# A change to a kernel

A Trainium2 kernel in Tile for eight cores. Each change is traced through the code before it is run; then its result is given, and at the end why.

## The inputs

From the reference program:

~~~python
D_MODEL = 1024
BATCH = 1
SEQ = 1024
DEPTH = 1
D_CONV_A = D_MODEL
D_CONV_B = D_MODEL
K_SHORT = 3
K_CONF = 31
D_IN = 3 * D_CONV_A + 2 * D_CONV_B + 2 * D_MODEL
N_GROUPS = 4
EXPERTS_PER_GROUP = 8
N_EXPERTS = N_GROUPS * EXPERTS_PER_GROUP
TOP_K = 2
D_EXPERT = D_MODEL // 2
BLOCK_ROWS = 128
RMS_EPS = 1e-6
LN_EPS = 1e-5
kernel_name = "hybrid_shortconv_conformer_hmoe_block"
_drawn_inputs = setup_float32
def setup_float32(seed: int = 0) -> dict:
    key = jax.random.key(0)
    ks = jax.random.split(key, 24)
    D, L = D_MODEL, DEPTH
    def nrm(k, shape, scale):
        return jax.random.normal(k, shape, jnp.float32) * scale
    return {
        "x": nrm(ks[0], (BATCH, SEQ, D), 1.0),
        "c": nrm(ks[1], (BATCH, D), 1.0),
        "w_ada": nrm(ks[2], (L, D, 6 * D), 0.5 * D ** -0.5),
        "b_ada": nrm(ks[3], (L, 6 * D), 0.02),
        "g_norm1": 1.0 + nrm(ks[4], (L, D), 0.05),
        "w_in": nrm(ks[5], (L, D, D_IN), D ** -0.5),
        "conv_a": nrm(ks[6], (L, K_SHORT, D_CONV_A), K_SHORT ** -0.5),
        "w_a_out": nrm(ks[7], (L, D_CONV_A, D), D_CONV_A ** -0.5),
        "conv_b": nrm(ks[8], (L, K_CONF, D_CONV_B), K_CONF ** -0.5),
        "b_conv_b": nrm(ks[9], (L, D_CONV_B), 0.02),
        "ln_conv_g": 1.0 + nrm(ks[10], (L, D_CONV_B), 0.05),
        "ln_conv_b": nrm(ks[11], (L, D_CONV_B), 0.02),
        "w_b_out": nrm(ks[12], (L, D_CONV_B, D), D_CONV_B ** -0.5),
        "w_o": nrm(ks[13], (L, D, D), D ** -0.5),
        "g_norm2": 1.0 + nrm(ks[14], (L, D), 0.05),
        "w_router_g": nrm(ks[15], (L, D, N_GROUPS), D ** -0.5),
        "b_router_g": nrm(ks[16], (L, N_GROUPS), 0.01),
        "w_router_e": nrm(ks[17], (L, D, N_EXPERTS), D ** -0.5),
        "b_router_e": nrm(ks[18], (L, N_EXPERTS), 0.01),
        "w_gate": nrm(ks[19], (L, N_EXPERTS, D, D_EXPERT), D ** -0.5),
        "w_up": nrm(ks[20], (L, N_EXPERTS, D, D_EXPERT), D ** -0.5),
        "w_down": nrm(ks[21], (L, N_EXPERTS, D_EXPERT, D), D_EXPERT ** -0.5),
        "g_final": 1.0 + nrm(ks[22], (D,), 0.05),
    }
def setup_float32(seed=0):
    import zlib
    import numpy as np
    out = dict(_drawn_inputs(seed))
    spreads = {}
    factors = {'b_conv_b': 8.0,
     'ln_conv_g': 6.513,
     'ln_conv_b': 8.0,
     'g_norm2': 3.245,
     'b_router_g': 8.0,
     'b_router_e': 6.962}
    for name, (base, spread) in spreads.items():
        noise = np.random.default_rng([zlib.crc32(name.encode()), seed]).standard_normal(out[name].shape)
        drawn = base * np.exp(spread * noise) if base else spread * noise
        out[name] = __import__('jax').numpy.asarray(drawn.astype(out[name].dtype))
    for name, factor in factors.items():
        out[name] = (out[name] * factor).astype(out[name].dtype)
    return out
def setup_inputs():
    return {k: jnp.asarray(v).astype(jnp.bfloat16) for k, v in setup_float32(0).items()}
~~~

## The kernel

This version passes the check below. Parts that the changes do not touch are left out, as marked.

~~~python
from concourse import mybir
import concourse.bass as bass
from concourse import masks
from concourse.replica_groups import get_cc_xor_peer_info
BF = mybir.dt.bfloat16
F32 = mybir.dt.float32
F16 = mybir.dt.float16
U32 = mybir.dt.uint32
I32 = mybir.dt.int32
ALU = mybir.AluOpType
ACTF = mybir.ActivationFunctionType
RG = [list(range(8))]
ALL = ("core_a", "core_b", "hbm")
class Pinned:
    def __init__(self, tc, engine):
        self.tc, self.engine = tc, engine
    def __getattr__(self, name):
        call = getattr(self.engine, name)
        def pinned(*a, **k):
            ins = call(*a, **k)
            return ins if ins is None else self.tc.keep_in_program_order(ins)
        return pinned
def input_shard_spec():
    return {
        "conv_a": (None, None, ALL),
        "conv_b": (None, None, ALL),
        "b_conv_b": (None, ALL),
        "w_gate": (None, ALL, None, None),
        "w_up": (None, ALL, None, None),
        "w_down": (None, ALL, None, None),
    }
def kernel(tc, ins, outs):
    nc = tc.nc
    with nc.allow_non_contiguous_dma(reason="small vectors"):
        _body(tc, nc, ins, outs)
def _body(tc, nc, ins, outs):
    from contextlib import ExitStack
    es = ExitStack()
    with es:
        cst = es.enter_context(tc.tile_pool(name="cst", bufs=1))
        wp = es.enter_context(tc.tile_pool(name="wp", bufs=6))
        wk = es.enter_context(tc.tile_pool(name="wk", bufs=1))
        ps = es.enter_context(tc.tile_pool(name="ps", bufs=1, space=bass.MemoryType.PSUM))
        dr = es.enter_context(tc.tile_pool(name="dr", bufs=1, space=bass.MemoryType.DRAM))
        def big(name, dt=BF):
            return wp.tile([128, 8192], dt, name=name, tag="s16")
        def t2(name, shape, dt):
            return wk.tile(shape, dt, name=name, tag="t2", bufs=9)
        def t4(name, shape, dt=F32):
            return wk.tile(shape, dt, name=name, tag="t4", bufs=4)
        def t8(name, shape, dt):
            return wk.tile(shape, dt, name=name, tag="t8", bufs=3)
        def bank(dtype=F32):
            n = 512 if dtype == F32 else 1024
            return ps.tile([128, n], dtype, name="bank", tag="bank", bufs=8)
        V, A, T, G = (Pinned(tc, e) for e in (nc.vector, nc.scalar, nc.tensor, nc.gpsimd))
        queue = []
        def dep(a, b):
            tc.add_manual_dep(a.ins, b.ins.name, mybir.DependencyInfo(mybir.DependencyClass.Sync, mybir.DependencyReason.DATA),
                              reason="pace")
        def bulk(out, in_, window=4, after=None):
            d = nc.sync.dma_start(out=out, in_=in_)
            if after is not None:
                dep(d, after)
            if len(queue) >= window:
                dep(d, queue[-window])
            queue.append(d)
            return d
        ug = wk.tile([128, 1056], F16, name="ug")
        nc.vector.memset(ug[:], 0.0)
        def warm(n):
            p = bank()
            for _ in range(n):
                T.matmul(p[:], idb[:], ug[:, 0:512], start=True, stop=True)
        pid = nc.sync.partition_id()
        vecA = cst.tile([16, 128], BF, name="vecA")
# ... lines 77 to 80 left out
        for q in range(2):
            bulk(wada1[:, 4 * q:4 * q + 4, :], w_ada[:, 4 * q:4 * q + 4, bass.ds(pid * 256, 256)])
        bada1 = cst.tile([2, 256], BF, name="bada1")
        nc.vector.memset(bada1[:], 0.0)
        nc.sync.dma_start(out=bada1[0:1, :], in_=ins["b_ada"][:, bass.ds(pid * 256, 256)])
        xr_t = big("xr")
        xr = xr_t[:].rearrange("p (n d) -> p n d", n=8)
        x_v = ins["x"][0].rearrange("(n p) d -> p n d", p=128)
        for n in range(8):
            bulk(xr[:, n, :], x_v[:, n, :])
        B_, C_, X_, U_, V_, GA_, GB_ = range(7)
        win_t = big("win")
        win = win_t[:, 0:7168].rearrange("p (s k c) -> p s k c", k=8, s=7)
        w_in = ins["w_in"][0].rearrange("(k p) (s c) -> p s k c", p=128, s=7)
        cb = cst.tile([8, 512], BF, name="cb")
        nc.vector.memset(cb[:], 0.0)
        cva = cst.tile([20, 128], BF, name="cva")
        def load_win(s):
            bulk(win[:, s, :, :], w_in[:, s, :, bass.ds(pid * 128, 128)])
# ... lines 100 to 111 left out
        bada2 = cst.tile([1, 512], BF, name="bada2")
# ... lines 113 to 117 left out
        id32 = cst.tile([128, 128], F32, name="id32")
        idb = cst.tile([128, 128], BF, name="idb")
# ... lines 120 to 122 left out
        idh = cst.tile([8, 8], F16, name="idh")
        nc.vector.tensor_copy(idh[:], id32[0:8, 0:8])
        onesb = cst.tile([128, 128], BF, name="onesb")
        nc.vector.memset(onesb[:], 1.0)
        mhalf = cst.tile([128, 8], F32, name="mhalf")
        nc.vector.memset(mhalf[:], -0.5)
        ones1 = cst.tile([1, 2], BF, name="ones1")
        nc.vector.memset(ones1[:], 0.0)
        nc.vector.memset(ones1[:, 0:1], 1.0)
        dum = cst.tile([128, 2], F32, name="dum")
# ... lines 133 to 135 left out
        vTa = cst.tile([128, 16], F32, name="vTa")
        V.tensor_copy(vTa[:], pv[:, 0:16])
        g1T = vTa[:, 8:16]
        scf = cst.tile([128, 8], F32, name="scf")
        A.activation(scf[:], vTa[:, 0:8], ACTF.Silu)
        scb = cst.tile([128, 8, 2], F16, name="scb")
# ... lines 142 to 148 left out
        ss = cst.tile([128, 8], F32, name="ss")
        rst = cst.tile([128, 8], F32, name="rst")
        dgx = wk.tile([128, 8, 128], F16, name="dgx", tag="dgx")
        hT_t = big("hT", F16)
        hT = hT_t[:].rearrange("p (k t) -> p k t", k=8)
        def square(n, eng):
            junk = t2("junk", [128, 1024], BF)
            if eng is A:
                A.activation(junk[:], xr[:, n, :], ACTF.Square, accum_out=ss[:, n:n + 1])
            else:
                V.scalar_tensor_tensor(junk[:], xr[:, n, :], 1.0, xr[:, n, :], ALU.mult, ALU.mult, accum_out=ss[:, n:n + 1])
        def rst_of(a, b):
            V.tensor_scalar(rst[:, a:b], ss[:, a:b], 1.0 / 1024, 1e-6, ALU.mult, ALU.add)
            G.tensor_tensor(rst[:, a:b], rst[:, a:b], mhalf[:, a:b], ALU.pow)
        def dg_of(m, eng):
            if eng is A:
                A.activation(dgx[:, m, :], id32[:], ACTF.Copy, scale=rst[:, m:m + 1])
            else:
                V.tensor_scalar(dgx[:, m, :], id32[:], rst[:, m:m + 1], None, ALU.mult)
        square(0, A)
        mod1 = cst.tile([2, 256], F32, name="mod1")
        V.tensor_copy(mod1[:], pm[0:2, 0:256])
        modr = cst.tile([16, 256], F32, name="modr")
# ... lines 172 to 184 left out
        square(5, V)
        def xhat(hf, ns, ks, banks):
            for n in ns:
                for k, p in zip(ks, banks):
                    T.matmul(p[:, n * 128:(n + 1) * 128], xr[:, 4 * hf + n, k * 128:(k + 1) * 128], dgx[:, 4 * hf + n, :], start=True, stop=True)
        def modulate(hf, ks, banks):
            for k, p in zip(ks, banks):
                o = hT[:, k, hf * 512:(hf + 1) * 512]
                if k % 2 == 0:
                    V.tensor_scalar(o, p[:], A1[:, k:k + 1], modT[:, k:k + 1], ALU.mult, ALU.add)
                else:
                    A.activation(o, p[:], ACTF.Identity, bias=modT[:, k:k + 1], scale=A1[:, k:k + 1])
        first = [bank() for _ in range(6)]
# ... lines 198 to 201 left out
        mrow = cst.tile([128, 2, 8, 2], F32, name="mrow")
        V.tensor_copy(mrow[:].rearrange("p j r h -> p (j r h)"), pmT[:, 0:32])
        modT_ = cst.tile([128, 8, 2], F32, name="modT")
        V.tensor_tensor(modT_[:].rearrange("p r j -> p j r"), mrow[:, :, :, 0], mrow[:, :, :, 1], ALU.add)
        modT = modT_[:].rearrange("p r j -> p (r j)")
        A1 = cst.tile([128, 8], F32, name="A1")
# ... lines 208 to 216 left out
        xo = cst.tile([128, 1024], BF, name="xo")
        wa_t, wb_t, wo_t = big("wa"), big("wb"), big("wo")
        wa = wa_t[:].rearrange("p (k f) -> p k f", k=8)
        wb = wb_t[:].rearrange("p (k f) -> p k f", k=8)
        wo = wo_t[:].rearrange("p (k f) -> p k f", k=8)
        for t, nm in ((wa, "w_a_out"), (wb, "w_b_out"), (wo, "w_o")):
            v = ins[nm][0].rearrange("(k p) f -> p k f", p=128)
            for q in range(4):
                bulk(t[:, 2 * q:2 * q + 2, :], v[:, 2 * q:2 * q + 2, :])
        bulk(xo[:], ins["x"][0][bass.ds(pid * 128, 128), :])
        g2b = cst.tile([128, 1024], BF, name="g2b")
        bulk(g2b[:], ins["g_norm2"][:].to_broadcast([128, 1024]))
        wr = cst.tile([128, 8, 36], BF, name="wr")
        bulk(wr[:, :, 0:4], ins["w_router_g"][0].rearrange("(k p) f -> p k f", p=128))
        bulk(wr[:, :, 4:36], ins["w_router_e"][0].rearrange("(k p) f -> p k f", p=128))
        rb = cst.tile([128, 36], BF, name="rb")
        bulk(rb[:, 0:4], ins["b_router_g"][:].to_broadcast([128, 4]))
        bulk(rb[:, 4:36], ins["b_router_e"][:].to_broadcast([128, 32]))
        triu = cst.tile([128, 128], BF, name="triu")
        nc.gpsimd.affine_select(out=triu[:], in_=onesb[:], pattern=[[1, 128]], base=0, channel_multiplier=-1,
                                compare_op=ALU.is_gt, fill=0.0)
        iof = cst.tile([128, 128], F32, name="iof")
        nc.gpsimd.iota(iof[:], pattern=[[1, 128]], base=0, channel_multiplier=0, allow_small_or_imprecise_dtypes=True)
        thr = cst.tile([128, 8], F32, name="thr")
        nc.gpsimd.iota(thr[:], pattern=[[128, 8]], base=128, channel_multiplier=0, allow_small_or_imprecise_dtypes=True)
        iob = cst.tile([128, 128], BF, name="iob")
        nc.gpsimd.tensor_copy(iob[:], iof[:])
        tok = cst.tile([128, 8, 4], F32, name="tok")
        nc.gpsimd.iota(tok[:], pattern=[[128, 8], [0, 4]], base=0, channel_multiplier=1, allow_small_or_imprecise_dtypes=True)
        dump = cst.tile([128, 1], F32, name="dump")
        nc.gpsimd.iota(dump[:], pattern=[[1, 1]], base=1024, channel_multiplier=1, allow_small_or_imprecise_dtypes=True)
        wrf = cst.tile([128, 8, 36], F32, name="wrf")
        nc.gpsimd.tensor_copy(wrf[:], wr[:])
        vals = cst.tile([128, 8, 4, 3], F16, name="vals")
# ... lines 251 to 257 left out
        cvT = cst.tile([128, 52], F32, name="cvT")
        nc.vector.tensor_copy(cvT[:], pc[:, 0:52])
        lng, lnb = cvT[:, 36:44], cvT[:, 44:52]
        mask = cst.tile([128, 32], F32, name="mask")
# ... lines 262 to 265 left out
        Wd = cst.tile([128, 32, 32], BF, name="Wd")
        nc.vector.tensor_tensor(Wd[:], mask[:].unsqueeze(1).to_broadcast([128, 32, 32]),
                                cvT[:, 0:32].unsqueeze(2).to_broadcast([128, 32, 32]), ALU.mult)
        diag = cst.tile([128, 3, 128], BF, name="diag")
        for j in range(3):
            nc.vector.tensor_scalar(diag[:, j, :], idb[:], cvT[:, 32 + j:33 + j], None, ALU.mult)
        def zhalf(s, h, eng=nc.tensor):
            p = bank()
            for k in range(8):
                eng.matmul(p[:], win[:, s, k, :], hT[:, k, h * 512:(h + 1) * 512], start=(k == 0), stop=(k == 7))
            return p
# ... lines 277 to 279 left out
        pa = wk.tile([128, 1026], F16, name="pa")
        nc.vector.memset(pa[:], 0.0)
        snd1 = t4("snd1", [128, 8, 2, 128], F16)
        rcv1 = cst.tile([128, 8, 2, 128], F16, name="rcv1")
        def second_half():
            for q in range(2):
                ks = range(4 * q, 4 * q + 4)
                banks = [bank() for _ in ks]
                xhat(1, range(4), ks, banks)
                modulate(1, ks, banks)
# ... lines 290 to 312 left out
        mod2 = cst.tile([1, 512], F16, name="mod2")
        nc.vector.tensor_tensor(mod2[:], pm2[0:1, :], bada2[:], ALU.add)
        modr2 = cst.tile([8, 512], F16, name="modr2")
# ... lines 316 to 331 left out
        def a2a(dst, src):
            d = dst[:].rearrange("p r a t -> p r (a t)")
            s = src[:].rearrange("p r a t -> p r (a t)")
            with tc.collective(replica_groups=RG, shared_outs=[dst[:]], sems=1) as cc:
                inc = cc.remote_dma_broadcast_einops(d, s, remote_sem=cc.sems[0], rearrange="R p S f -> S p R f")
                cc.wait_inc(cc.sems[0], inc, acquire=[dst[:]])
# ... lines 338 to 340 left out
        def gate(i, h):
            z = zhalf((GA_, GB_)[i], h, T)
            A.activation(snd2[:, 4 * h:4 * h + 4, i, :], z[:].rearrange("p (s t) -> p s t", s=4), ACTF.Tanh, scale=0.5)
# ... lines 344 to 350 left out
        sh2T = cst.tile([128, 32], F16, name="sh2T")
# ... lines 352 to 357 left out
        cr = cst.tile([128, 36], F32, name="cr")
# ... lines 359 to 364 left out
        st = cst.tile([128, 4], F32, name="st")
# ... lines 366 to 370 left out
        ones32 = cst.tile([128, 128], F32, name="ones32")
# ... lines 372 to 376 left out
        part = dr.tile([1152, 1024], BF, name="part")
        zer = wk.tile([128, 1024], BF, name="zer", tag="dgx")
        nc.vector.memset(zer[:], 0.0)
        gu = [None] * 4
        dn = [None] * 4
        def load_gu(e, half, after=None):
            if half == 0:
                t = big("gu")
                gu[e] = [t[:, 4096 * i:4096 * (i + 1)].rearrange("p (k f) -> p k f", k=8) for i in range(2)]
            v = ins[("w_gate", "w_up")[half]][0, e].rearrange("(k p) f -> p k f", p=128)
            for q in range(4):
                bulk(gu[e][half][:, 2 * q:2 * q + 2, :], v[:, 2 * q:2 * q + 2, :], after=after if q == 0 else None)
        def load_dn(e, after=None):
            if e % 2 == 0:
                t = big("dn")
                dn[e:e + 2] = [t[:, 4096 * i:4096 * (i + 1)].rearrange("p (k f) -> p k f", k=4) for i in range(2)]
            v = ins["w_down"][0, e].rearrange("(k p) f -> p k f", p=128)
            for r in range(4):
                bulk(dn[e][:, r:r + 1, :], v[:, r:r + 1, :], after=after if r == 0 else None)
        load_gu(0, 0)
        load_gu(0, 1, usq_done)
# ... lines 398 to 404 left out
        ohs = cst.tile([8, 8, 128], F16, name="ohs")
        nc.vector.tensor_copy(ohs[:], id32[0:8, 0:8].unsqueeze(2).to_broadcast([8, 8, 128]))
        bm = t8("bm", [128, 3, 1024], F16)
        gt1, sh2, gt2 = bm[:, 0, :], bm[:, 1, :], bm[:, 2, :]
        A2 = cst.tile([128, 1024], F32, name="A2")
        def row(j):
            p = bank()
            T.matmul(p[:], ohs[:, j, :], modr2[:], start=True, stop=True)
            return p
        def row_copy(dst, j, scale=1.0):
            for h in range(2):
                A.activation(dst[:, h * 512:(h + 1) * 512], row(j + h)[:], ACTF.Copy, scale=scale)
# ... lines 417 to 450 left out
        x1 = cst.tile([128, 1024], F32, name="x1")
# ... lines 452 to 455 left out
        ss2 = cst.tile([128, 4], F32, name="ss2")
# ... lines 457 to 472 left out
        def rstd(dst, a, b):
            V.tensor_tensor(dst, a, b, ALU.add)
            V.tensor_scalar(dst, dst, 1.0 / 1024, 1e-6, ALU.mult, ALU.add)
            G.tensor_tensor(dst, dst, mhalf[:, 0:1], ALU.pow)
# ... lines 477 to 481 left out
        h2all = dr.tile([1024, 1024], BF, name="h2all")
        lg = cst.tile([128, 40], F32, name="lg")
        V.memset(lg[:], -1e30)
        V.scalar_tensor_tensor(lg[:, 0:4], pl[:, 0:4], ss2[:, 2:3], cr[:, 0:4], ALU.mult, ALU.add)
        le = cst.tile([128, 32], F32, name="le")
        V.scalar_tensor_tensor(le[:], pl[:, 4:36], ss2[:, 2:3], cr[:, 4:36], ALU.mult, ALU.add)
        gm = cst.tile([128, 8], F32, name="gm")
        gi = cst.tile([128, 8], U32, name="gi")
        V.max_with_indices(gm[:], gi[:], lg[:, 0:8])
        r_ = cst.tile([128, 16], F32, name="r_")
        V.tensor_copy(r_[:, 0:1], gi[:, 0:1])
        V.tensor_scalar(r_[:, 1:2], gm[:, 0:1], -1.0, None, ALU.mult)
        ex = cst.tile([128, 4], F32, name="ex")
        A.activation(ex[:], lg[:, 0:4], ACTF.Exp, bias=r_[:, 1:2], accum_out=r_[:, 2:3])
        pen = cst.tile([128, 4], F32, name="pen")
# ... lines 497 to 499 left out
        em = cst.tile([128, 8], F32, name="em")
        ei = cst.tile([128, 8], U32, name="ei")
# ... lines 502 to 509 left out
        w32 = cst.tile([128, 2, 32], F32, name="w32")
        V.tensor_scalar(w32[:, 0, :], iof[:, 0:32], r_[:, 4:5], r_[:, 9:10], ALU.is_equal, ALU.mult)
        V.tensor_scalar(w32[:, 1, :], iof[:, 0:32], r_[:, 5:6], r_[:, 10:11], ALU.is_equal, ALU.mult)
        ws = cst.tile([128, 8, 4], F32, name="ws")
        V.tensor_tensor(ws[:].rearrange("p s e -> p (s e)"), w32[:, 0, :], w32[:, 1, :], ALU.add)
        wl = cst.tile([128, 8, 4], F32, name="wl")
        with tc.collective(replica_groups=RG, shared_outs=[h2all[:], wl[:]], sems=2) as cc:
            inc0 = cc.remote_dma_broadcast_einops(h2all[:], h2b[:], remote_sem=cc.sems[0], repeat="R p f -> S (R p) f")
            inc1 = cc.remote_dma_broadcast_einops(wl[:], ws[:], remote_sem=cc.sems[1], rearrange="R p S e -> S p R e")
            cc.wait_inc(cc.sems[1], inc1, acquire=[wl[:]])
            cc.wait_inc(cc.sems[0], inc0, acquire=[h2all[:]])
        row_copy(gt2, 6)
        sel = cst.tile([128, 8, 4], BF, name="sel")
        got_wl = nc.vector.tensor_scalar(sel[:], wl[:], 0.0, None, ALU.is_gt)
        load_dn(0, got_wl)
        nsel = cst.tile([128, 32], F32, name="nsel")
        nc.vector.tensor_scalar(nsel[:], wl[:].rearrange("p r e -> p (r e)"), 0.0, 4096.0, ALU.is_le, ALU.mult)
        def ranks(flags, n, p):
            nc.tensor.matmul(p[:, 0:8 * n], triu[:], flags[:].rearrange("p r e -> p (r e)"), start=True, stop=False)
            for j in range(7):
                nc.tensor.matmul(p[:, n * (j + 1):8 * n], onesb[:], flags[:, j:j + 1, :].to_broadcast([128, 7 - j, n]), start=False, stop=(j == 6))
            return p
        prk = ranks(sel, 4, bank())
        pcnt = bank()
        for R in range(8):
            nc.tensor.matmul(pcnt[:, 0:4], onesb[:], sel[:, R, :], start=(R == 0), stop=(R == 7))
        rk = cst.tile([128, 8, 4], F32, name="rk")
        nc.vector.tensor_tensor(rk[:].rearrange("p r e -> p (r e)"), prk[:, 0:32], nsel[:], ALU.add)
        rkb = cst.tile([128, 8, 4], BF, name="rkb")
        nc.vector.tensor_copy(rkb[:], rk[:])
        nc.vector.scalar_tensor_tensor(vals[:, :, :, 1], tok[:], -1024.0, rk[:], ALU.add, ALU.subtract)
        nc.vector.tensor_copy(vals[:, :, :, 2], wl[:])
        over = cst.tile([128, 5], F32, name="over")
        V.tensor_scalar(over[:, 0:4], pcnt[:, 0:4], -128.0, 0.0, ALU.add, ALU.max)
        V.tensor_reduce(over[:, 4:5], over[:, 0:4], mybir.AxisListType.X, ALU.add)
        overi = cst.tile([128, 7], I32, name="overi")
        V.memset(overi[:, 5:6], 0)
        V.tensor_copy(overi[:, 0:5], over[:])
        V.tensor_scalar(overi[:, 6:7], over[:, 4:5], 0.0, None, ALU.is_equal)
        gix = cst.tile([128, 4], U32, name="gix")
        six = cst.tile([128, 4], U32, name="six")
        wsl = cst.tile([128, 4], F32, name="wsl")
        xe_t = t8("xe", [128, 4, 1024], BF)
        xes = [xe_t[:, e, :] for e in range(4)]
        def slots(rank, val, ix, xe, n, own=None):
            S, pix = own or (t2("S", [128, 8, 128], BF)[:], bank())
            V.tensor_tensor(S, iob[:].unsqueeze(1).to_broadcast([128, 8, 128]), rank.to_broadcast([128, 8, 128]), ALU.is_equal)
            for R in range(8):
                T.matmul(pix[:, 0:2 + n], S[:, R, :], val(R), start=(R == 0), stop=(R == 7))
            gi_, si_, w_ = ix
            A.copy(gi_, pix[:, 0:1])
            got = nc.gpsimd.indirect_dma_start(out=xe, out_offset=None, in_=h2all[:], in_offset=bass.IndirectOffsetOnAxis(ap=gi_, axis=0))
            A.activation(si_, pix[:, 1:2], ACTF.Identity, bias=dump[:, 0:1])
            A.copy(w_, pix[:, 2:2 + n])
            return got
        engines = [mybir.EngineType.PE, mybir.EngineType.DVE, mybir.EngineType.Activation, mybir.EngineType.Pool, mybir.EngineType.SP]
        for e in range(4):
            if e == 1:
                fits = nc.values_load(overi[0:1, 6:7], engines=engines, min_val=0, max_val=1)
            got = slots(rkb[:, :, e:e + 1], lambda R: vals[:, R, e, :], [t[:, e:e + 1] for t in (gix, six, wsl)], xes[e], 1)
            if e < 3:
                warm(2)
        load_gu(2, 1, got)
        load_dn(1)
        for h in range(2):
# ... lines 575 to 577 left out
        gfb = cst.tile([128, 1024], BF, name="gfb")
        bulk(gfb[:], ins["g_final"].rearrange("(o f) -> o f", o=1).to_broadcast([128, 1024]))
        XT = [t2("xeT", [128, 8, 128], BF) for _ in range(2)]
        SG = [t2("sg", [128, 512], F32) for _ in range(2)]
        HH = [t2("hh", [128, 4, 128], BF) for _ in range(2)]
        YY = [t2("Y", [128, 1024], BF) for _ in range(2)]
        PGU = [[bank(), bank()] for _ in range(2)]
        PY = [bank() for _ in range(3)]
        PF = bank(BF)
        def front(xe, xeT):
            for k in range(8):
                nc.tensor.transpose(PF[:, k * 128:(k + 1) * 128], xe[:, k * 128:(k + 1) * 128], idb[:])
            nc.scalar.copy(xeT, PF[:].rearrange("p (k t) -> p k t", k=8))
        def mid(e, xeT, banks, sg, hh):
            for p, w in zip(banks, gu[e]):
                for j in range(4):
                    c = slice(j * 128, (j + 1) * 128)
                    for k in range(8):
                        nc.tensor.matmul(p[:, c], w[:, k, c], xeT[:, k, :], start=(k == 0), stop=(k == 7))
            nc.scalar.activation(sg, banks[0][:], ACTF.Silu)
            nc.vector.tensor_tensor(hh, banks[1][:].rearrange("p (j t) -> p j t", j=4), sg.rearrange("p (j t) -> p j t", j=4), ALU.mult)
        def down(e, hhT, scale):
            for h in range(2):
                py = PY[turn[0] % 3]
                turn[0] += 1
                for k in range(4):
                    nc.tensor.matmul(py[:], hhT[:, k, :], dn[e][:, k, h * 512:(h + 1) * 512], start=(k == 0), stop=(k == 3))
                scale(py, slice(h * 512, (h + 1) * 512))
        turn = [0]
        def add_rows(Y, ix):
            nc.gpsimd.indirect_dma_start(out=part[:], out_offset=bass.IndirectOffsetOnAxis(ap=ix, axis=0),
                                         in_=Y, in_offset=None, compute_op=ALU.add)
        def first(e):
            front(xes[e], XT[e % 2][:])
        def main(e):
            mid(e, XT[e % 2][:], PGU[e % 2], SG[e % 2][:], HH[e % 2][:])
        def back(e):
            Y = YY[e % 2]
            down(e, HH[e % 2], lambda py, c: nc.vector.scalar_tensor_tensor(Y[:, c], py[:], wsl[:, e:e + 1], gt2[:, c], ALU.mult, ALU.mult))
            add_rows(Y[:], six[:, e:e + 1])
        osel = cst.tile([128, 8, 4], F32, name="osel")
        oany = cst.tile([128, 8, 1], BF, name="oany")
        ork = cst.tile([128, 8, 1], F32, name="ork")
        orkb = cst.tile([128, 8, 1], BF, name="orkb")
        oval = cst.tile([128, 8, 6], F16, name="oval")
        oix, osix = cst.tile([128, 1], U32, name="oix"), cst.tile([128, 1], U32, name="osix")
        ow = cst.tile([128, 4], F32, name="ow")
        ocnt = cst.tile([128, 10], F32, name="ocnt")
        o8 = t8("o8", [128, 4, 1024], BF)
        oxe, oY = o8[:, 0, :], o8[:, 1, :]
        oS, oxeT = (o8[:, i, :].rearrange("p (k t) -> p k t", k=8) for i in (2, 3))
        o4 = t4("o4", [128, 1024])
        osg = o4[:, 0:512]
        ohh = t2("ohh", [128, 4, 128], BF)
        oacc = t4("oacc", [128, 1024])
        def over_slots():
            nc.vector.tensor_copy(orkb[:], ork[:])
            nc.vector.scalar_tensor_tensor(oval[:, :, 1:2], tok[:, :, 0:1], -1024.0, ork[:], ALU.add, ALU.subtract)
            slots(orkb[:], lambda R: oval[:, R, :], [oix[:], osix[:], ow[:]], oxe, 4, (oS, PY[1]))
        def over_expert(e, between=lambda: None):
            mid(e, oxeT, PGU[(e + 1) % 2], osg, ohh[:])
            between()
            down(e, ohh, lambda py, c: nc.vector.scalar_tensor_tensor(oacc[:, c], py[:], ow[:, e:e + 1], oacc[:, c], ALU.mult, ALU.add))
        def over_rows():
            nc.vector.tensor_tensor(oY, oacc[:], gt2[:], ALU.mult)
            add_rows(oY, osix[:])
        def has_over(e):
            return nc.values_load(overi[0:1, e:e + 1], engines=engines[:4], min_val=0, max_val=1024) > 0
        for t in [HH[1], ohh, o8]:
            nc.vector.memset(t[:, 0, 0:1], 0.0)
        for t in [SG[1], *YY, o4, oacc]:
            nc.vector.memset(t[:, 0:1], 0.0)
        for t in [*PGU[1], *PY]:
            nc.tensor.matmul(t[:], idb[:], ug[:, 0:512], start=True, stop=True)
        first(0)
        first(1)
        main(0)
        with tc.If(fits) as cmp:
            for e in range(1, 4):
                if e < 3:
                    first(e + 1)
                main(e)
                back(e - 1)
            back(3)
        with cmp.Else():
            nc.vector.tensor_scalar(osel[:], rk[:], 2048.0, None, ALU.is_lt)
            nc.vector.scalar_tensor_tensor(osel[:], rk[:], 128.0, osel[:], ALU.is_ge, ALU.mult)
            nc.vector.tensor_reduce(oany[:], osel[:], mybir.AxisListType.X, ALU.max)
            nc.vector.tensor_copy(oval[:, :, 0:1], tok[:, :, 0:1])
            nc.vector.tensor_tensor(oval[:, :, 2:6], osel[:], wl[:], ALU.mult)
            nc.vector.memset(oacc[:], 0.0)
            ranks(oany, 1, PY[0])
            for R in range(8):
                nc.tensor.matmul(PY[0][:, 8:9], onesb[:], oany[:, R, :], start=(R == 0), stop=(R == 7))
            nc.vector.tensor_scalar(ork[:], oany[:], -8192.0, 8192.0, ALU.mult, ALU.add)
            nc.vector.tensor_tensor(ork[:, :, 0], ork[:, :, 0], PY[0][:, 0:8], ALU.add)
            nc.vector.tensor_scalar(ocnt[:, 0:8], thr[:], PY[0][:, 8:9], None, ALU.is_lt)
            nc.vector.tensor_reduce(ocnt[:, 8:9], ocnt[:, 0:8], mybir.AxisListType.X, ALU.add)
            nc.vector.tensor_copy(overi[:, 5:6], ocnt[:, 8:9])
            over_slots()
            main(1)
            front(oxe, oxeT)
            for e in range(4):
                if e == 2:
                    main(2)
                step = (lambda: back(0), lambda: first(2), lambda: back(1), lambda: first(3))[e]
                with tc.If(has_over(e)) as cmp1:
                    over_expert(e, step)
                with cmp1.Else():
                    step()
            over_rows()
            main(3)
            back(2)
            back(3)
            more = nc.values_load(overi[0:1, 5:6], engines=engines, min_val=0, max_val=8)
            with tc.If(more > 0):
                with tc.For_i(0, more, 1):
                    nc.vector.tensor_scalar(ork[:], ork[:], -128.0, None, ALU.add)
                    over_slots()
                    front(oxe, oxeT)
                    nc.vector.memset(oacc[:], 0.0)
                    for e in range(4):
                        with tc.If(has_over(e)):
                            over_expert(e)
                    over_rows()
        warm(30)
        mrc_t = big("mrc")
        mrc = mrc_t[:].rearrange("p (q r f) -> p q r f", q=4, r=8)
        pieces = [mrc[:, q] for q in range(4)]
        with tc.collective(replica_groups=RG, shared_outs=pieces, sems=4) as cc:
            for q in range(4):
                inc = cc.remote_dma_broadcast_einops(pieces[q], part[0:1024, q * 256:(q + 1) * 256], remote_sem=cc.sems[q],
# ... lines 710 to 714 left out
        ss3 = cst.tile([128, 8], F32, name="ss3")
# ... lines 716 to 726 left out
        G.tensor_tensor(ss3[:, 5:6], ss3[:, 4:5], mhalf[:, 0:1], ALU.pow)
        ob = t2("ob", [128, 4, 256], BF)
        oall_t = big("oall")
        oall = oall_t[:].rearrange("p (q r d) -> p q r d", q=4, r=8)
        o_v = outs[0][0].rearrange("(r p) (q d) -> p q r d", p=128, q=4)
        for q in range(4):
            c = slice(q * 256, (q + 1) * 256)
            if q % 2 == 0:
                V.tensor_scalar(ob[:, q, :], xg[:, c], ss3[:, 5:6], None, ALU.mult)
# ... lines 736 to 754 left out
~~~

## The check

Each version is built for the chip and then run in the instruction-level simulator with its race detector on. The run must end, and the outputs must be finite and agree with the reference within bounds. A version can fail by a data race, a semaphore race, a deadlock, NaN or inf, wrong values, a read of memory that it has not written, or a refusal by the build. The simulator fills memory that was never written with NaN and refuses most reads of bytes that still belong to an earlier tile. Tile gives a tile its slot at its first write; tiles of one tag take their slots in the order in which the code first writes them, while other ready work may be reordered; a deadlock over slots is found when the kernel is built.

## Change 1, to the kernel above

~~~diff
--- before.py
+++ after.py
@@ -38,12 +38,14 @@
     es = ExitStack()
     with es:
         cst = es.enter_context(tc.tile_pool(name="cst", bufs=1))
-        wp = es.enter_context(tc.tile_pool(name="wp", bufs=6))
+        wp = es.enter_context(tc.tile_pool(name="wp", bufs=1))
         wk = es.enter_context(tc.tile_pool(name="wk", bufs=1))
         ps = es.enter_context(tc.tile_pool(name="ps", bufs=1, space=bass.MemoryType.PSUM))
         dr = es.enter_context(tc.tile_pool(name="dr", bufs=1, space=bass.MemoryType.DRAM))
-        def big(name, dt=BF):
-            return wp.tile([128, 8192], dt, name=name, tag="s16")
+        arena = wp.tile([128, 6, 8192], BF, name="arena")
+        def big(slot, dt=BF):
+            a = arena[:, slot, :]
+            return a if dt == BF else a.bitcast(dt)
         def t2(name, shape, dt):
             return wk.tile(shape, dt, name=name, tag="t2", bufs=9)
         def t4(name, shape, dt=F32):
@@ -83,13 +85,13 @@
         bada1 = cst.tile([2, 256], BF, name="bada1")
         nc.vector.memset(bada1[:], 0.0)
         nc.sync.dma_start(out=bada1[0:1, :], in_=ins["b_ada"][:, bass.ds(pid * 256, 256)])
-        xr_t = big("xr")
-        xr = xr_t[:].rearrange("p (n d) -> p n d", n=8)
+        xr_t = big(0)
+        xr = xr_t.rearrange("p (n d) -> p n d", n=8)
         x_v = ins["x"][0].rearrange("(n p) d -> p n d", p=128)
         for n in range(8):
             bulk(xr[:, n, :], x_v[:, n, :])
         B_, C_, X_, U_, V_, GA_, GB_ = range(7)
-        win_t = big("win")
+        win_t = big(1)
         win = win_t[:, 0:7168].rearrange("p (s k c) -> p s k c", k=8, s=7)
         w_in = ins["w_in"][0].rearrange("(k p) (s c) -> p s k c", p=128, s=7)
         cb = cst.tile([8, 512], BF, name="cb")
@@ -149,8 +151,8 @@
         ss = cst.tile([128, 8], F32, name="ss")
         rst = cst.tile([128, 8], F32, name="rst")
         dgx = wk.tile([128, 8, 128], F16, name="dgx", tag="dgx")
-        hT_t = big("hT", F16)
-        hT = hT_t[:].rearrange("p (k t) -> p k t", k=8)
+        hT_t = big(2, F16)
+        hT = hT_t.rearrange("p (k t) -> p k t", k=8)
         def square(n, eng):
             junk = t2("junk", [128, 1024], BF)
             if eng is A:
@@ -215,10 +217,10 @@
         for m in range(4, 8):
             dg_of(m, (A, V)[m % 2])
         xo = cst.tile([128, 1024], BF, name="xo")
-        wa_t, wb_t, wo_t = big("wa"), big("wb"), big("wo")
-        wa = wa_t[:].rearrange("p (k f) -> p k f", k=8)
-        wb = wb_t[:].rearrange("p (k f) -> p k f", k=8)
-        wo = wo_t[:].rearrange("p (k f) -> p k f", k=8)
+        wa_t, wb_t, wo_t = big(3), big(4), big(5)
+        wa = wa_t.rearrange("p (k f) -> p k f", k=8)
+        wb = wb_t.rearrange("p (k f) -> p k f", k=8)
+        wo = wo_t.rearrange("p (k f) -> p k f", k=8)
         for t, nm in ((wa, "w_a_out"), (wb, "w_b_out"), (wo, "w_o")):
             v = ins[nm][0].rearrange("(k p) f -> p k f", p=128)
             for q in range(4):
@@ -238,7 +240,7 @@
         iof = cst.tile([128, 128], F32, name="iof")
         nc.gpsimd.iota(iof[:], pattern=[[1, 128]], base=0, channel_multiplier=0, allow_small_or_imprecise_dtypes=True)
         thr = cst.tile([128, 8], F32, name="thr")
-        nc.gpsimd.iota(thr[:], pattern=[[128, 8]], base=128, channel_multiplier=0, allow_small_or_imprecise_dtypes=True)
+        nc.gpsimd.iota(thr[:], pattern=[[128, 8]], base=0, channel_multiplier=0, allow_small_or_imprecise_dtypes=True)
         iob = cst.tile([128, 128], BF, name="iob")
         nc.gpsimd.tensor_copy(iob[:], iof[:])
         tok = cst.tile([128, 8, 4], F32, name="tok")
@@ -381,14 +383,14 @@
         dn = [None] * 4
         def load_gu(e, half, after=None):
             if half == 0:
-                t = big("gu")
+                t = big(e)
                 gu[e] = [t[:, 4096 * i:4096 * (i + 1)].rearrange("p (k f) -> p k f", k=8) for i in range(2)]
             v = ins[("w_gate", "w_up")[half]][0, e].rearrange("(k p) f -> p k f", p=128)
             for q in range(4):
                 bulk(gu[e][half][:, 2 * q:2 * q + 2, :], v[:, 2 * q:2 * q + 2, :], after=after if q == 0 else None)
         def load_dn(e, after=None):
             if e % 2 == 0:
-                t = big("dn")
+                t = big(4 + e // 2)
                 dn[e:e + 2] = [t[:, 4096 * i:4096 * (i + 1)].rearrange("p (k f) -> p k f", k=4) for i in range(2)]
             v = ins["w_down"][0, e].rearrange("(k p) f -> p k f", p=128)
             for r in range(4):
@@ -524,12 +526,13 @@
         load_dn(0, got_wl)
         nsel = cst.tile([128, 32], F32, name="nsel")
         nc.vector.tensor_scalar(nsel[:], wl[:].rearrange("p r e -> p (r e)"), 0.0, 4096.0, ALU.is_le, ALU.mult)
-        def ranks(flags, n, p):
+        def ranks(flags, n):
+            p = bank()
             nc.tensor.matmul(p[:, 0:8 * n], triu[:], flags[:].rearrange("p r e -> p (r e)"), start=True, stop=False)
             for j in range(7):
                 nc.tensor.matmul(p[:, n * (j + 1):8 * n], onesb[:], flags[:, j:j + 1, :].to_broadcast([128, 7 - j, n]), start=False, stop=(j == 6))
             return p
-        prk = ranks(sel, 4, bank())
+        prk = ranks(sel, 4)
         pcnt = bank()
         for R in range(8):
             nc.tensor.matmul(pcnt[:, 0:4], onesb[:], sel[:, R, :], start=(R == 0), stop=(R == 7))
@@ -539,34 +542,35 @@
         nc.vector.tensor_copy(rkb[:], rk[:])
         nc.vector.scalar_tensor_tensor(vals[:, :, :, 1], tok[:], -1024.0, rk[:], ALU.add, ALU.subtract)
         nc.vector.tensor_copy(vals[:, :, :, 2], wl[:])
-        over = cst.tile([128, 5], F32, name="over")
-        V.tensor_scalar(over[:, 0:4], pcnt[:, 0:4], -128.0, 0.0, ALU.add, ALU.max)
-        V.tensor_reduce(over[:, 4:5], over[:, 0:4], mybir.AxisListType.X, ALU.add)
-        overi = cst.tile([128, 7], I32, name="overi")
-        V.memset(overi[:, 5:6], 0)
-        V.tensor_copy(overi[:, 0:5], over[:])
-        V.tensor_scalar(overi[:, 6:7], over[:, 4:5], 0.0, None, ALU.is_equal)
+        over = cst.tile([128, 8], F32, name="over")
+        nc.vector.memset(over[:], -1.0)
+        V.tensor_scalar(over[:, 0:4], pcnt[:, 0:4], -128.0, None, ALU.add)
+        ocnt = cst.tile([128, 33], F32, name="ocnt")
+        V.tensor_tensor(ocnt[:, 0:32].rearrange("p (e i) -> p e i", e=4), over[:, 0:4].unsqueeze(2).to_broadcast([128, 4, 8]),
+                        thr[:].unsqueeze(1).to_broadcast([128, 4, 8]), ALU.is_gt)
+        V.tensor_reduce(ocnt[:, 32:33], ocnt[:, 0:32], mybir.AxisListType.X, ALU.add)
+        overi = cst.tile([128, 2], I32, name="overi")
+        V.tensor_copy(overi[:, 0:1], ocnt[:, 32:33])
         gix = cst.tile([128, 4], U32, name="gix")
         six = cst.tile([128, 4], U32, name="six")
         wsl = cst.tile([128, 4], F32, name="wsl")
         xe_t = t8("xe", [128, 4, 1024], BF)
         xes = [xe_t[:, e, :] for e in range(4)]
-        def slots(rank, val, ix, xe, n, own=None):
-            S, pix = own or (t2("S", [128, 8, 128], BF)[:], bank())
-            V.tensor_tensor(S, iob[:].unsqueeze(1).to_broadcast([128, 8, 128]), rank.to_broadcast([128, 8, 128]), ALU.is_equal)
+        def slots(rank, val, ix, xe, between=lambda: None):
+            S, pix = t2("S", [128, 8, 128], BF), bank()
+            V.tensor_tensor(S[:], iob[:].unsqueeze(1).to_broadcast([128, 8, 128]), rank.to_broadcast([128, 8, 128]), ALU.is_equal)
+            between()
             for R in range(8):
-                T.matmul(pix[:, 0:2 + n], S[:, R, :], val(R), start=(R == 0), stop=(R == 7))
+                T.matmul(pix[:, 0:3], S[:, R, :], val(R), start=(R == 0), stop=(R == 7))
             gi_, si_, w_ = ix
             A.copy(gi_, pix[:, 0:1])
             got = nc.gpsimd.indirect_dma_start(out=xe, out_offset=None, in_=h2all[:], in_offset=bass.IndirectOffsetOnAxis(ap=gi_, axis=0))
             A.activation(si_, pix[:, 1:2], ACTF.Identity, bias=dump[:, 0:1])
-            A.copy(w_, pix[:, 2:2 + n])
+            A.copy(w_, pix[:, 2:3])
             return got
         engines = [mybir.EngineType.PE, mybir.EngineType.DVE, mybir.EngineType.Activation, mybir.EngineType.Pool, mybir.EngineType.SP]
         for e in range(4):
-            if e == 1:
-                fits = nc.values_load(overi[0:1, 6:7], engines=engines, min_val=0, max_val=1)
-            got = slots(rkb[:, :, e:e + 1], lambda R: vals[:, R, e, :], [t[:, e:e + 1] for t in (gix, six, wsl)], xes[e], 1)
+            got = slots(rkb[:, :, e:e + 1], lambda R: vals[:, R, e, :], [t[:, e:e + 1] for t in (gix, six, wsl)], xes[e])
             if e < 3:
                 warm(2)
         load_gu(2, 1, got)
@@ -578,131 +582,99 @@
         gfb = cst.tile([128, 1024], BF, name="gfb")
         bulk(gfb[:], ins["g_final"].rearrange("(o f) -> o f", o=1).to_broadcast([128, 1024]))
         XT = [t2("xeT", [128, 8, 128], BF) for _ in range(2)]
-        SG = [t2("sg", [128, 512], F32) for _ in range(2)]
-        HH = [t2("hh", [128, 4, 128], BF) for _ in range(2)]
-        YY = [t2("Y", [128, 1024], BF) for _ in range(2)]
-        PGU = [[bank(), bank()] for _ in range(2)]
-        PY = [bank() for _ in range(3)]
-        PF = bank(BF)
         def front(xe, xeT):
+            p = bank(BF)
             for k in range(8):
-                nc.tensor.transpose(PF[:, k * 128:(k + 1) * 128], xe[:, k * 128:(k + 1) * 128], idb[:])
-            nc.scalar.copy(xeT, PF[:].rearrange("p (k t) -> p k t", k=8))
-        def mid(e, xeT, banks, sg, hh):
-            for p, w in zip(banks, gu[e]):
+                T.transpose(p[:, k * 128:(k + 1) * 128], xe[:, k * 128:(k + 1) * 128], idb[:])
+            A.copy(xeT[:], p[:].rearrange("p (k t) -> p k t", k=8))
+        def mid(w, xeT):
+            pg, pu = bank(), bank()
+            for half, p in enumerate((pg, pu)):
                 for j in range(4):
-                    c = slice(j * 128, (j + 1) * 128)
                     for k in range(8):
-                        nc.tensor.matmul(p[:, c], w[:, k, c], xeT[:, k, :], start=(k == 0), stop=(k == 7))
-            nc.scalar.activation(sg, banks[0][:], ACTF.Silu)
-            nc.vector.tensor_tensor(hh, banks[1][:].rearrange("p (j t) -> p j t", j=4), sg.rearrange("p (j t) -> p j t", j=4), ALU.mult)
-        def down(e, hhT, scale):
+                        T.matmul(p[:, j * 128:(j + 1) * 128], w(half, k, j), xeT[:, k, :], start=(k == 0), stop=(k == 7))
+            sg = t2("sg", [128, 512], F32)
+            A.activation(sg[:], pg[:], ACTF.Silu)
+            hh = t2("hh", [128, 4, 128], BF)
+            V.tensor_tensor(hh[:], pu[:].rearrange("p (j t) -> p j t", j=4), sg[:].rearrange("p (j t) -> p j t", j=4), ALU.mult)
+            return hh
+        def back(w, hh, weight, ix):
+            Y = t2("Y", [128, 1024], BF)
             for h in range(2):
-                py = PY[turn[0] % 3]
-                turn[0] += 1
+                c = slice(h * 512, (h + 1) * 512)
+                py = bank()
                 for k in range(4):
-                    nc.tensor.matmul(py[:], hhT[:, k, :], dn[e][:, k, h * 512:(h + 1) * 512], start=(k == 0), stop=(k == 3))
-                scale(py, slice(h * 512, (h + 1) * 512))
-        turn = [0]
-        def add_rows(Y, ix):
+                    T.matmul(py[:], hh[:, k, :], w(k, c), start=(k == 0), stop=(k == 3))
+                V.scalar_tensor_tensor(Y[:, c], py[:], weight, gt2[:, c], ALU.mult, ALU.mult)
             nc.gpsimd.indirect_dma_start(out=part[:], out_offset=bass.IndirectOffsetOnAxis(ap=ix, axis=0),
-                                         in_=Y, in_offset=None, compute_op=ALU.add)
-        def first(e):
-            front(xes[e], XT[e % 2][:])
+                                         in_=Y[:], in_offset=None, compute_op=ALU.add)
+        rk2 = cst.tile([128, 8, 4], F32, name="rk2")
+        om = cst.tile([128, 8], F32, name="om")
+        oi = cst.tile([128, 8], U32, name="oi")
+        oh = cst.tile([128, 5], F32, name="oh")
+        orw = cst.tile([128, 2, 8, 4], F32, name="orw")
+        ors = cst.tile([128, 2, 8, 1], F32, name="ors")
+        orb = cst.tile([128, 8, 1], BF, name="orb")
+        oval = cst.tile([128, 8, 3], F16, name="oval")
+        oix, osix = cst.tile([128, 1], U32, name="oix"), cst.tile([128, 1], U32, name="osix")
+        ow = cst.tile([128, 1], F32, name="ow")
+        oxe = t2("oxe", [128, 1024], BF)
+        oxT = t2("oxT", [128, 8, 128], BF)
+        def over_slots(between=lambda: None):
+            V.max_with_indices(om[:], oi[:], over[:])
+            V.tensor_copy(oh[:, 4:5], oi[:, 0:1])
+            V.tensor_copy(overi[:, 1:2], oi[:, 0:1])
+            V.tensor_scalar(oh[:, 0:4], iof[:, 0:4], oh[:, 4:5], None, ALU.is_equal)
+            V.tensor_tensor(orw[:, 0], rk2[:], oh[:, 0:4].unsqueeze(1).to_broadcast([128, 8, 4]), ALU.mult)
+            V.tensor_tensor(orw[:, 1], wl[:], oh[:, 0:4].unsqueeze(1).to_broadcast([128, 8, 4]), ALU.mult)
+            V.tensor_reduce(ors[:], orw[:], mybir.AxisListType.X, ALU.add)
+            V.tensor_copy(orb[:], ors[:, 0])
+            V.scalar_tensor_tensor(oval[:, :, 1:2], tok[:, :, 0:1], -1024.0, ors[:, 0], ALU.add, ALU.subtract)
+            V.tensor_copy(oval[:, :, 2:3], ors[:, 1])
+            slots(orb[:], lambda R: oval[:, R, :], [oix[:], osix[:], ow[:]], oxe[:], between)
+            V.scalar_tensor_tensor(over[:, 0:4], oh[:, 0:4], -128.0, over[:, 0:4], ALU.mult, ALU.add)
+            V.scalar_tensor_tensor(rk2[:], oh[:, 0:4].unsqueeze(1).to_broadcast([128, 8, 4]), -128.0, rk2[:], ALU.mult, ALU.add)
+        def over_e():
+            return nc.values_load(overi[0:1, 1:2], engines=engines[:1], min_val=0, max_val=3)
+        def over_mid():
+            e = over_e()
+            return mid(lambda half, k, j: arena[:, bass.ds(e, 1), half * 4096 + k * 512 + j * 128:half * 4096 + k * 512 + j * 128 + 128].rearrange("p s f -> p (s f)"), oxT)
+        dnv = arena[:, 4:6, :].rearrange("p s (h k f) -> p (s h) k f", h=2, k=4)
+        def over_back(hh):
+            e = over_e()
+            back(lambda k, c: dnv[:, bass.ds(e, 1), k, c].rearrange("p s f -> p (s f)"), hh, ow[:], osix[:])
         def main(e):
-            mid(e, XT[e % 2][:], PGU[e % 2], SG[e % 2][:], HH[e % 2][:])
-        def back(e):
-            Y = YY[e % 2]
-            down(e, HH[e % 2], lambda py, c: nc.vector.scalar_tensor_tensor(Y[:, c], py[:], wsl[:, e:e + 1], gt2[:, c], ALU.mult, ALU.mult))
-            add_rows(Y[:], six[:, e:e + 1])
-        osel = cst.tile([128, 8, 4], F32, name="osel")
-        oany = cst.tile([128, 8, 1], BF, name="oany")
-        ork = cst.tile([128, 8, 1], F32, name="ork")
-        orkb = cst.tile([128, 8, 1], BF, name="orkb")
-        oval = cst.tile([128, 8, 6], F16, name="oval")
-        oix, osix = cst.tile([128, 1], U32, name="oix"), cst.tile([128, 1], U32, name="osix")
-        ow = cst.tile([128, 4], F32, name="ow")
-        ocnt = cst.tile([128, 10], F32, name="ocnt")
-        o8 = t8("o8", [128, 4, 1024], BF)
-        oxe, oY = o8[:, 0, :], o8[:, 1, :]
-        oS, oxeT = (o8[:, i, :].rearrange("p (k t) -> p k t", k=8) for i in (2, 3))
-        o4 = t4("o4", [128, 1024])
-        osg = o4[:, 0:512]
-        ohh = t2("ohh", [128, 4, 128], BF)
-        oacc = t4("oacc", [128, 1024])
-        def over_slots():
-            nc.vector.tensor_copy(orkb[:], ork[:])
-            nc.vector.scalar_tensor_tensor(oval[:, :, 1:2], tok[:, :, 0:1], -1024.0, ork[:], ALU.add, ALU.subtract)
-            slots(orkb[:], lambda R: oval[:, R, :], [oix[:], osix[:], ow[:]], oxe, 4, (oS, PY[1]))
-        def over_expert(e, between=lambda: None):
-            mid(e, oxeT, PGU[(e + 1) % 2], osg, ohh[:])
-            between()
-            down(e, ohh, lambda py, c: nc.vector.scalar_tensor_tensor(oacc[:, c], py[:], ow[:, e:e + 1], oacc[:, c], ALU.mult, ALU.add))
-        def over_rows():
-            nc.vector.tensor_tensor(oY, oacc[:], gt2[:], ALU.mult)
-            add_rows(oY, osix[:])
-        def has_over(e):
-            return nc.values_load(overi[0:1, e:e + 1], engines=engines[:4], min_val=0, max_val=1024) > 0
-        for t in [HH[1], ohh, o8]:
-            nc.vector.memset(t[:, 0, 0:1], 0.0)
-        for t in [SG[1], *YY, o4, oacc]:
-            nc.vector.memset(t[:, 0:1], 0.0)
-        for t in [*PGU[1], *PY]:
-            nc.tensor.matmul(t[:], idb[:], ug[:, 0:512], start=True, stop=True)
-        first(0)
-        first(1)
-        main(0)
-        with tc.If(fits) as cmp:
-            for e in range(1, 4):
-                if e < 3:
-                    first(e + 1)
-                main(e)
-                back(e - 1)
-            back(3)
-        with cmp.Else():
-            nc.vector.tensor_scalar(osel[:], rk[:], 2048.0, None, ALU.is_lt)
-            nc.vector.scalar_tensor_tensor(osel[:], rk[:], 128.0, osel[:], ALU.is_ge, ALU.mult)
-            nc.vector.tensor_reduce(oany[:], osel[:], mybir.AxisListType.X, ALU.max)
-            nc.vector.tensor_copy(oval[:, :, 0:1], tok[:, :, 0:1])
-            nc.vector.tensor_tensor(oval[:, :, 2:6], osel[:], wl[:], ALU.mult)
-            nc.vector.memset(oacc[:], 0.0)
-            ranks(oany, 1, PY[0])
-            for R in range(8):
-                nc.tensor.matmul(PY[0][:, 8:9], onesb[:], oany[:, R, :], start=(R == 0), stop=(R == 7))
-            nc.vector.tensor_scalar(ork[:], oany[:], -8192.0, 8192.0, ALU.mult, ALU.add)
-            nc.vector.tensor_tensor(ork[:, :, 0], ork[:, :, 0], PY[0][:, 0:8], ALU.add)
-            nc.vector.tensor_scalar(ocnt[:, 0:8], thr[:], PY[0][:, 8:9], None, ALU.is_lt)
-            nc.vector.tensor_reduce(ocnt[:, 8:9], ocnt[:, 0:8], mybir.AxisListType.X, ALU.add)
-            nc.vector.tensor_copy(overi[:, 5:6], ocnt[:, 8:9])
-            over_slots()
-            main(1)
-            front(oxe, oxeT)
-            for e in range(4):
-                if e == 2:
-                    main(2)
-                step = (lambda: back(0), lambda: first(2), lambda: back(1), lambda: first(3))[e]
-                with tc.If(has_over(e)) as cmp1:
-                    over_expert(e, step)
-                with cmp1.Else():
-                    step()
-            over_rows()
-            main(3)
-            back(2)
-            back(3)
-            more = nc.values_load(overi[0:1, 5:6], engines=engines, min_val=0, max_val=8)
-            with tc.If(more > 0):
-                with tc.For_i(0, more, 1):
-                    nc.vector.tensor_scalar(ork[:], ork[:], -128.0, None, ALU.add)
-                    over_slots()
-                    front(oxe, oxeT)
-                    nc.vector.memset(oacc[:], 0.0)
-                    for e in range(4):
-                        with tc.If(has_over(e)):
-                            over_expert(e)
-                    over_rows()
+            return mid(lambda half, k, j: gu[e][half][:, k, j * 128:(j + 1) * 128], XT[e % 2])
+        def finish(e, hh):
+            back(lambda k, c: dn[e][:, k, c], hh, wsl[:, e:e + 1], six[:, e:e + 1])
+        V.tensor_scalar(rk2[:], rk[:], -128.0, None, ALU.add)
+        V.tensor_copy(oval[:, :, 0:1], tok[:, :, 0:1])
+        more = nc.values_load(overi[0:1, 0:1], engines=engines, min_val=0, max_val=32)
+        def fronts():
+            front(xes[0], XT[0])
+            front(xes[1], XT[1])
+        over_slots(fronts)
+        hh = {0: main(0)}
+        for e in range(1, 4):
+            if e < 3:
+                front(xes[e + 1], XT[(e + 1) % 2])
+            hh[e] = main(e)
+            if e == 3:
+                with tc.If(more > 0):
+                    front(oxe, oxT)
+                    over_hh = over_mid()
+            finish(e - 1, hh[e - 1])
+        with tc.If(more > 0):
+            over_back(over_hh)
+        finish(3, hh[3])
+        with tc.If(more > 1):
+            with tc.For_i(1, more, 1):
+                over_slots()
+                front(oxe, oxT)
+                over_back(over_mid())
         warm(30)
-        mrc_t = big("mrc")
-        mrc = mrc_t[:].rearrange("p (q r f) -> p q r f", q=4, r=8)
+        mrc_t = big(0)
+        mrc = mrc_t.rearrange("p (q r f) -> p q r f", q=4, r=8)
         pieces = [mrc[:, q] for q in range(4)]
         with tc.collective(replica_groups=RG, shared_outs=pieces, sems=4) as cc:
             for q in range(4):
@@ -726,8 +698,8 @@
         V.tensor_scalar(ss3[:, 4:5], ss3[:, 4:5], 1.0 / 1024, 1e-6, ALU.mult, ALU.add)
         G.tensor_tensor(ss3[:, 5:6], ss3[:, 4:5], mhalf[:, 0:1], ALU.pow)
         ob = t2("ob", [128, 4, 256], BF)
-        oall_t = big("oall")
-        oall = oall_t[:].rearrange("p (q r d) -> p q r d", q=4, r=8)
+        oall_t = big(1)
+        oall = oall_t.rearrange("p (q r d) -> p q r d", q=4, r=8)
         o_v = outs[0][0].rearrange("(r p) (q d) -> p q r d", p=128, q=4)
         for q in range(4):
             c = slice(q * 256, (q + 1) * 256)
~~~

### Trace

1. The diff, in its order.
   - The `wp` pool goes from 6 buffers of tag `s16` to one tile `arena` of [128, 6, 8192] BF. `big(slot)` now returns a slice of it.
   - `xr`, `win`, `hT`, `wa`, `wb`, `wo` take slots 0 to 5; `gu[e]` takes slot e; `dn` takes 4 and 5; `mrc` takes 0 and `oall` takes 1.
   - `thr` has base 0.
   - `ranks` takes its own bank.
   - `over` is [128, 8] filled with -1.0, `ocnt` counts passes, and `overi` is [128, 2].
   - `slots` writes three columns and takes `between`.
   - The expert functions take tiles and banks per call, from tags `t2` and `bank`.
   - New tiles are `rk2`, `om`, `oi`, `oh`, `orw`, `ors`, `orb`, `oval`, `oxe`, `oxT`.
   - The two-way `If(fits)` becomes one `over_slots(fronts)` outside any branch, two `If(more > 0)`, and a `For_i(1, more, 1)`.

2. Arena bytes: 6 × 8192 × 2 = 98304 per partition. The old pool held six slots of 16384 bytes, also 98304, so its space does not grow. F16 and BF are both two bytes, so `a.bitcast(dt)` for `hT` keeps 8192 elements.

3. Can a new user of a slot overwrite the old one? Slot 0 goes `xr`, `gu[0]`, `mrc`; slot 3 goes `wa`, `gu[3]`; slots 4 and 5 go `wb`, `wo`, then `dn`. All are accesses to one tile, so the tracked overlap orders each write behind the earlier readers instead of a slot release. `xr` was the oldest of six before and is the first replaced now. Some load calls are in left-out lines; printed ones such as `load_gu(0, 0)` and `load_dn(0, got_wl)` agree with this. No fault appears here.

4. Does the pass count come out right? `thr` is 0, 128, ..., 896. `over[:, 0:4]` is count − 128. For count 128, 0 > 0 is false, so 0 passes. For 129, 1 > 0 gives 1. For 257, 129 exceeds 0 and 128, giving 2. For 1024, 896 exceeds 0 to 768, giving 7. Four experts give at most 28, under `max_val=32`. `ocnt[:, 0:32]` is written before the reduce reads it. `pcnt` gives the same counts on every partition, since `onesb` is all ones. The count is right.

5. Slots of `t2` (9). Late in the code `XT[0]`, `XT[1]`, `oxe`, `oxT`, `hh[2]`, `hh[3]`, `over_hh` are at most seven, leaving at least two for `sg` and `Y`. The `sg` tiles end at the multiply and `hh[0]`, `hh[1]` end in `finish`, so slots come back without needing a later tile. The printed lines show no cycle. In `front`, `mid` and `back` banks are taken singly or in pairs and drained by the reads that follow; 8 suffice.

6. The overflow pass where an expert does overflow. Suppose counts are 150, 60, 60, 60: `over` is 22, −68, −68, −68, −1, −1, −1, −1. The maximum is 22 at index 0, `oh` is 1, 0, 0, 0, and `ors[:, 0]` is `rk − 128` for expert 0. Ranks 128 to 149 map to 0 to 21. Lower ranks become negative and match nothing. Unselected tokens sit near 4096 − 128 and match nothing. Slots 22 to 127 get zeros: gather row 0 and scatter row 1024 + p. In F16 the token numbers below 1024 are exact. This trip is sound. `over` is then lowered to −106, and `rk2` by 128, for the next pass.

7. `over_mid` and `over_back` read `overi[0:1, 1:2]` with `max_val=3`. Both stand under `If(more > 0)` or in `For_i(1, more, 1)`. While a pass remains some `over` is above 0, so the index is 0 to 3. The bound holds, and slot e of `arena` matches `gu[e]`. `dnv` index e is slot 4 + e // 2, half e % 2, as `load_dn` lays it out.

8. Now the first `over_slots(fronts)`, which no `If` guards. What does it do on a core where nothing overflows? Take counts 70, 64, 60, 62. `over` is −58, −64, −68, −66, and the fill −1, −1, −1, −1. The fill is larger than every real entry. `V.max_with_indices(om[:], oi[:], over[:])` puts −1 first, from the filled columns, so `oi[:, 0]` is at least 4.

9. Follow that index. `oh[:, 0:4]` compares 0, 1, 2, 3 with a number of 4 or more: all zero. `orw[:, 0]` is `rk2` × 0 = 0, and `ors[:, 0]` is 0 for all 128 × 8 tokens. `orb` is therefore 0 everywhere. In `slots`, `iob == rank` is true in column 0 for every token, so `S[:, R, 0]` is 1 on all partitions for R = 0 to 7. No rank is pushed out of the range 0 to 127, because the −128 and the 4096 were both multiplied by zero.

10. The matmuls sum `oval[:, R, 0]`, the token number 128R + p, over all tokens for output slot 0: 0 + 1 + ... + 1023 = 523776. Slots 1 to 127 get 0. `A.copy(gi_, pix[:, 0:1])` writes 523776 to `oix[0]`. The next line gathers `h2all[:]` at `ap=gi_`. `h2all` is [1024, 1024], so row 523776 does not exist. The call gives no bound and no condition. The destination column is also spoilt, −524800 + 1024 before the U32 write, but its scatter is in `over_back` behind `more > 0`.

11. Does a line keep this from arising? The weight column is 0, but it scales only later products, not the address. `more` is loaded before the call, yet the first branch on it is after. The condition is that all four counts of some core are below 127. Total selections are 1024 × 2 = 2048 over 32 experts: 64 on average, 256 per core of four. Eight cores would each need an expert with at least 127 to avoid it. That takes at least 8 × 127 = 1016 of 2048 selections in eight experts, one on each core. The removed code went into its overflow part only when `fits` was 0, so that protection is gone. The drawn routing is skewed by scaled biases, but such a pattern on all eight cores is improbable.

12. Operand legality of the rest: `max_with_indices` has 8 columns in SBUF; PSUM inputs appear once per Vector instruction (`py` with `gt2` in SBUF, `pu` with `sg`), within the Trainium skill's PSUM page limit of one PSUM tensor input. GpSimd touches only SBUF and DRAM. Every byte of `oval` is written before the matmuls: column 0 before `over_slots`, columns 1 and 2 inside it. These close.

13. Weighing: the arena aliasing and the runtime-indexed weights hold as far as the printed lines show. The fault met first is the unguarded gather on any core whose four counts are all below 127, where the −1 padding wins the maximum and the index becomes 523776 in a table of 1024 rows. It depends on the data, not the schedule, and the data very probably supply such a core. The forecast is an out-of-bounds access.

Verdict before the run: it reads memory that it has not written, or goes out of bounds (chance of passing: 8 in 100).

### Result

The version read memory that it had not written, or went out of bounds.

~~~text
concourse.bass_interp.WorkerFailure: Worker process crashed during simulation: 1 (exit code 1), 2 (exit code 1), 3 (exit code 1), 4 (exit code 1), 5 (exit code 1), 6 (exit code 1), 7 (exit code 1)
Worker 1 raised ValueError: Out of bounds access - some indices were bigger than the bounds check: 1023. The first is 523776 as a uint32, in I-1282.
(The other workers' errors are in this exception's `raised`, and on stderr.)
~~~

## Trying a fix

Steps 8 to 10 found this fault: 523776 is the token sum in `oix[0]`, and 1023 is the last row of `h2all`. The repair must keep the `-1.0` padding from beating real entries, the least being -128; the fill serves every use of `over`.

~~~diff
--- before.py
+++ after.py
@@ -544,5 +544,5 @@
         nc.vector.tensor_copy(vals[:, :, :, 2], wl[:])
         over = cst.tile([128, 8], F32, name="over")
-        nc.vector.memset(over[:], -1.0)
+        nc.vector.memset(over[:], -4096.0)
         V.tensor_scalar(over[:, 0:4], pcnt[:, 0:4], -128.0, None, ALU.add)
         ocnt = cst.tile([128, 33], F32, name="ocnt")
~~~

With every count at least 0, the maximum now falls in columns 0 to 3. Without overflow the chosen ranks minus 128 are negative, and unselected ones stay near 3968, so `S` is zero and the gather takes row 0. Later passes pick a positive entry. The fill adds no space and no order. What remains is what the crash hid: `over_hh` crossing two `If` blocks, tiles allocated in the loop, and the runtime-indexed arena. Chance of passing: 77 in 100.

The patched version passed the check.

The run confirms that a fill below every real entry removes the out-of-bounds gather; it was not run on a chip. It does not show which branches or how many loop passes ran. The patch cures the fault: `oi[:, 0]` now stays in 0 to 3 at its source, with no order added, no overlap lost and all of the change kept.

## Why change 1 failed

An entry that pads an argmax must lie below every value a real entry can take, or the argmax can return an index that names nothing real. The index limit comes from the message and the shape of `h2all`. A chip would also be given that same row number, by the code's own arithmetic; what it does then is not run. Before the change the overflow gather stood under `cmp.Else()` of `If(fits)`.

The trace in hindsight. The forecast was right, and steps 8 to 10 decided it.

Step 1 is false in one detail that changes nothing: it lists `oval` among the new tiles, but the earlier kernel already had it with six columns.

Step 11's improbability of all eight cores was a guess; workers 1 to 7 crashed, and worker 1's index settles it for that core. Step 3 leaned on left-out lines. The patched version passed, so the arena aliasing and the runtime-indexed weights raised nothing in that run.

To carry over. When a guarded block becomes unconditional, run it with the case the guard excluded, and check that padding in an argmax stays below every value the real entries can take.
